# A change to a kernel

A Trainium2 kernel in Tile. Each change is traced through the code before it is run; then its result is given, and at the end why.

## The inputs

From the reference program:

~~~python
D_MODEL = 1024
BATCH = 1
SEQ = 256
DEPTH = 1
N_MIXERS = 4
RMS_EPS = 1e-6
N_MOD = 6
SB_HEADS = 16
SB_HEAD_DIM = D_MODEL // SB_HEADS
SB_QBLOCK = 128
GLA_HEADS = 4
GLA_DK = D_MODEL // (2 * GLA_HEADS)
GLA_DV = D_MODEL // GLA_HEADS
GLA_GATE_RANK = 16
GLA_GATE_TAU = 16.0
GLA_CHUNK = 64
GLA_IN = 2 * GLA_HEADS * GLA_DK + 2 * GLA_HEADS * GLA_DV + GLA_GATE_RANK
CONV_WIDTH = 3
DIL_PATTERNS = ((128, 1), (512, 4), (2048, 16))
DIL_GROUPS = len(DIL_PATTERNS)
DIL_HEADS = 8
DIL_HEAD_DIM = 64
DIL_QBLOCK = 128
MOE_GROUPS = 4
MOE_PER_GROUP = 8
MOE_EXPERTS = MOE_GROUPS * MOE_PER_GROUP
MOE_TOPK = 2
MOE_D_FF = D_MODEL // 2
MOE_BLOCK = 128
N_SB = (DEPTH + 3) // N_MIXERS
N_GLA = (DEPTH + 2) // N_MIXERS
N_CONV = (DEPTH + 1) // N_MIXERS
N_DIL = DEPTH // N_MIXERS
DEPTH_2 = 2
HEAD_DIM = 64
Q_BLOCK = 128
NEG_INF = -1e30
A_HEADS = 8
A_LATENT = 256
IDX_HEADS = 8
IDX_DIM = 64
TOPK_MAX = 256
B_HEADS = 4
C_HEADS = 16
REL_BUCKETS = 32
REL_MAX_DIST = 128
PEER_HEADS = 8
def setup_inputs(seed=0):
    out = dict(first_inputs(seed))
    for name, value in second_inputs(seed + 1).items():
        if name != "x":
            out[name + "_2"] = value
    return out
def setup_inputs(seed=0):
    import zlib
    import numpy as np
    out = dict(_drawn_inputs(seed))
    spreads = {}
    factors = {'ada_b': 3.432,
     'norm_g': 3.775,
     'moe_b_grp': 8.0,
     'moe_b_exp': 8.0,
     'norm_mix_2': 5.2,
     'norm_ffn_2': 4.685,
     'norm_final_2': 2.81,
     'a_kv_norm_2': 8.0,
     'b_subln_2': 8.0}
    for name, (base, spread) in spreads.items():
        noise = np.random.default_rng([zlib.crc32(name.encode()), seed]).standard_normal(out[name].shape)
        drawn = base * np.exp(spread * noise) if base else spread * noise
        out[name] = __import__('jax').numpy.asarray(drawn.astype(out[name].dtype))
    for name, factor in factors.items():
        out[name] = (out[name] * factor).astype(out[name].dtype)
    return out
~~~

## The kernel

This version passes the check below. Parts that the changes do not touch are left out, as marked.

~~~python
from contextlib import ExitStack
import numpy as np
import concourse.bass as bass
import concourse.bacc as bacc
import concourse.tile as tile
from concourse import mybir
F32 = mybir.dt.float32
F32R = mybir.dt.float32r
BF16 = mybir.dt.bfloat16
U32 = mybir.dt.uint32
I32 = mybir.dt.int32
AF = mybir.ActivationFunctionType
ALU = mybir.AluOpType
AX = mybir.AxisListType
PSUM = bass.MemoryType.PSUM
DRAM = bass.MemoryType.DRAM
P = 128
T = 256
D = 1024
NC = 8
EPS = 1e-6
NEG = -1e30
LOW = -3e38
SLOT = 2048
SB_H = 16
NE = 32
FF = 512
CAP = 64
EC = 4
EV_QI, EV_KI, EV_CKV, EV_QA, EV_QB, EV_KB, EV_VB = 0, 512, 640, 904, 1416, 1928, 2440
NT = 128
N_SPILL = 64
CONST = ["anti", "ge", "cum", "m_sb", "m_c"]
SMALL = [("ident", P), ("iota", P), ("one", P), ("strict", P), ("c1", 8), ("c2", 8), ("ng0", 8), ("ng1", 8), ("nm0", 8), ("nm1", 8),
         ("nf0", 8), ("nf1", 8), ("moe_br", 36), ("bf", 16), ("ab1", 48), ("ab2", 48), ("ab3", 48)]
SMALL_N = sum(w for _, w in SMALL)
class Ctx:
    pass
def const_arrays():
# ... lines 40 to 61 left out
    bucket = np.where(delta >= 0, bucket, 32)
    buckets = (np.arange(33)[:, None] == bucket[None, :]).astype(np.float32)
    return fixed, {"k_consts": consts, "k_buckets": buckets}
def setup(tc, ctx, aps):
    k = Ctx()
    k.tc, k.nc, k.a = tc, tc.nc, aps
    nc = tc.nc
    k.n, k.flip, k.lo = 0, False, ("dve", "pool", "dve", "pool")
    k.set, k.load, k.users = None, None, []
    k.bg, k.bgn = [], 0
    k.const = ctx.enter_context(tc.tile_pool(name="const", bufs=1))
    k.small = ctx.enter_context(tc.tile_pool(name="small", bufs=4))
    k.dram = ctx.enter_context(tc.tile_pool(name="dram", bufs=1, space=DRAM))
    k.xd = k.dram.tile([P, 2, D], F32, name="x_dram")
    k.gd = [k.dram.tile([P, D], F32, name=f"gate_dram{l}") for l in range(2)]
    k.g1d = k.dram.tile([P, D], F32, name="g1_dram")
    k.hh = k.const.tile([P, NC, T], F32R, name="hh")
    k.hl = k.const.tile([P, NC, T], F32R, name="hl")
    sm = k.const.tile([P, SMALL_N], F32, name="smalls")
    nc.sync.dma_start(sm, aps["k_small"])
    off = 0
    for n, w in SMALL:
        setattr(k, n, sm[:, off:off + w])
        off += w
    return k
def load_consts(k, pool):
    kc = tmp(k, pool, [P, len(CONST) * P], "kc", bufs=1)
    k.nc.sync.dma_start(kc, k.a["k_consts"])
    for i, n in enumerate(CONST):
        setattr(k, n, kc[:, i * P:(i + 1) * P])
def banks(k, name, **tags):
    k.tags = tags
    return k.tc.tile_pool(name="ps" + name, bufs=1, space=PSUM)
def bank(k, tag="w"):
    k.n += 1
    return k.pp.tile([P, 512], F32, name=f"{tag}{k.n}", tag=tag, bufs=k.tags[tag])
def wtile(k, shape, name, pool=None):
    k.n += 1
    n = int(np.prod(shape))
    t = (pool or k.ws).tile([P, k.slot], F32, name=f"{name}{k.n}", tag="ws")
    v = t[:, :n]
    if len(shape) == 2:
        v = v.rearrange("p (a b) -> p a b", a=shape[0])
    return v
def tmp(k, pool, shape, name, dt=F32, tag=None, bufs=None):
    k.n += 1
    return pool.tile(shape, dt, name=f"{name}{k.n}", tag=tag or name, bufs=bufs)
def split(k, pool, src, name, lo_eng="dve", bufs=2):
    nc = k.nc
    shape = list(src.shape)
    hi = tmp(k, pool, shape, name + "h", F32R, bufs=bufs)
    lo = tmp(k, pool, shape, name + "l", F32R, bufs=bufs)
    nc.scalar.copy(hi, src)
    if lo_eng == "dve":
        nc.vector.tensor_tensor(lo, src, hi, ALU.subtract)
    else:
        nc.gpsimd.tensor_tensor(lo, src, hi, ALU.subtract)
    return hi, lo
def load_split(k, w, c0, n, name):
    t = wtile(k, (NC, n), name)
    k.nc.sync.dma_start(t, w[:, c0:c0 + n].rearrange("(c p) n -> p c n", p=P))
    advance(k, k.bgn)
    out = []
    for q in range(4):
        hi, lo = split(k, k.wsp, t[:, 2 * q:2 * q + 2, :], "wsp", k.lo[q], bufs=4)
        out += [(hi[:, c, :], lo[:, c, :]) for c in range(2)]
    return out
def mm3(k, out, lhs, rhs, st):
    mm = k.nc.tensor.matmul
    mm(out, lhs[0], rhs[0], start=st, stop=True, skip_group_check=True)
    mm(out, lhs[0], rhs[1], start=False, stop=True, skip_group_check=True)
    mm(out, lhs[1], rhs[0], start=False, stop=True, skip_group_check=True)
SETS = {AF.Exp: "natural_log_exp_and_others", AF.Ln: "natural_log_exp_and_others", AF.Silu: "silu_and_others"}
def after(k, ins, prev):
    k.tc.add_manual_dep(ins.ins, prev.ins.name,
                        mybir.DependencyInfo(mybir.DependencyClass.NoSync, mybir.DependencyReason.DATA),
                        reason="table set order")
def act(k, out, in_, func, exact=False, **kw):
    want = "natural_log" if exact else SETS[func]
    if k.set != want:
        ld = k.nc.scalar.preload_act_table_set(want)
        for p in k.users:
            after(k, ld, p)
        k.set, k.load, k.users = want, ld, []
    ins = k.nc.scalar.activation(out, in_, func, **kw)
    after(k, ins, k.load)
    k.users.append(ins)
    return ins
def silu_cond(k, pool, c_cols, n, name):
    ca = pool.tile([P, NC, n], F32, name=name)
    k.nc.vector.memset(ca, 0.0)
    act(k, ca[:, :, 0], c_cols, AF.Silu)
    return ca
def ada_vec(k, l, v, rows=None, pe=False, part=4, get=None):
    nc = k.nc
    cond, w, bias, mod = k.cond[l], k.a[f"ada{l}"], k.ab[l], k.mod[l]
    for n in range(2):
        n0 = v * D + n * 512
        bcol = bias[:, v * NC + 4 * n:v * NC + 4 * n + 4]
        acc = tmp(k, k.aw, [P, 512], "adaacc", bufs=1)
        ps = bank(k, "a") if pe else None
        for kc in range(NC):
            if kc % part == 0:
                if kc:
                    yield
                wt = get() if get else wtile(k, (part, 512), "ada")
                nc.sync.dma_start(wt, w[kc * P:(kc + part) * P, n0:n0 + 512].rearrange("(c p) n -> p c n", p=P))
            c = kc % part
            if pe:
# ... lines 171 to 178 left out
        ps = bank(k)
# ... lines 180 to 194 left out
def advance(k, n=None):
    while k.bg and (n is None or n > 0):
        if next(k.bg[0], 0) == 0:
            k.bg.pop(0)
        elif n is not None:
            n -= 1
# ... lines 201 to 215 left out
def row_rstd(k, x, scratch):
    nc = k.nc
    ss = tmp(k, k.small, [P, 2], "rss")
    for th in range(2):
        k.users.append(nc.scalar.activation(scratch[:, th, :], x[:, th, :], AF.Square, accum_out=ss[:, th:th + 1]))
    return rstd_of(k, ss, D, [P, 2], "rrow")
def norm_T(k, g, sc, sh, pre=None):
    nc = k.nc
    gs = tmp(k, k.small, [P, NC], "ngs")
    nc.vector.scalar_tensor_tensor(gs, sc, 1.0, g, op0=ALU.add, op1=ALU.mult)
    xs = tmp(k, k.nw, [P, 2, D], "xs", bufs=1)
    r = row_rstd(k, k.x, xs)
    if pre is not None:
        gb = tmp(k, k.nw, [P, D], "gb", bufs=1)
        nc.sync.dma_start(gb, pre.partition_broadcast(P))
        ss = tmp(k, k.small, [P, 2], "rsg")
        for th in range(2):
            nc.vector.tensor_mul(k.x[:, th, :], k.x[:, th, :], gb)
            k.users.append(nc.scalar.activation(xs[:, th, :], k.x[:, th, :], AF.Square, accum_out=ss[:, th:th + 1]))
        nc.vector.tensor_mul(ss, ss, r)
        nc.vector.tensor_mul(ss, ss, r)
        r1, r = r, rstd_of(k, ss, D, [P, 2], "rrow2")
        nc.vector.tensor_mul(r, r, r1)
    for th in range(2):
        nc.vector.tensor_scalar_mul(xs[:, th, :], k.x[:, th, :], r[:, th:th + 1])
    if pre is not None:
        for th in range(2):
            nc.scalar.activation(k.x[:, th, :], k.x[:, th, :], AF.Copy, scale=r1[:, th:th + 1])
    for dp in range(4):
        ps = bank(k)
        for j in range(2):
            for th in range(2):
                nc.tensor.transpose(ps[:, j * T + th * P:j * T + th * P + P],
                                    xs[:, th, (2 * dp + j) * P:(2 * dp + j + 1) * P], k.ident)
        for j in range(2):
            dc = 2 * dp + j
            h = tmp(k, k.nw, [P, T], "hT", bufs=3)
            nc.scalar.activation(h, ps[:, j * T:(j + 1) * T], AF.Identity, bias=sh[:, dc:dc + 1], scale=gs[:, dc:dc + 1])
            nc.vector.tensor_copy(k.hh[:, dc, :], h)
            nc.vector.tensor_tensor(k.hl[:, dc, :], h, k.hh[:, dc, :], ALU.subtract)
    return gs, xs
def proj_psum(k, w, c0, n=256):
    parts = load_split(k, w, c0, n, "wT")
    ps = bank(k)
    for kc in range(NC):
        hi, lo = parts[kc]
        for i in range(n // P):
            cs = slice(i * P, (i + 1) * P)
            mm3(k, ps[:, i * T:(i + 1) * T], (hi[:, cs], lo[:, cs]), (k.hh[:, kc, :], k.hl[:, kc, :]), kc == 0 and i == 0)
    return ps[:, :n // P * T]
def proj_T(k, w, c0, n, dst, scale=1.0):
    src = proj_psum(k, w, c0, n).rearrange("p (m t) -> p m t", t=T)
    k.nc.scalar.activation(dst, src, AF.Copy, scale=scale)
def proj_rows(k, w, c0, n, dst):
    nc = k.nc
    parts = load_split(k, w, c0, n, "wR")
    ps = bank(k)
    for kc in range(NC):
        for th in range(2):
            ts = slice(th * P, (th + 1) * P)
            mm3(k, ps[:, th * 256:th * 256 + n], (k.hh[:, kc, ts], k.hl[:, kc, ts]), parts[kc], kc == 0 and th == 0)
    nc.scalar.copy(dst, ps.rearrange("p (h n) -> p h n", h=2)[:, :, :n])
def few_psum(k, pool, w, c0, n):
    nc = k.nc
    parts = load_split(k, w, c0, n, "wF")
    pt = bank(k)
    for kc in range(NC):
        mm3(k, pt[:n, :T], parts[kc], (k.hh[:, kc, :], k.hl[:, kc, :]), kc == 0)
    rT = tmp(k, pool, [n, T], f"few{n}", bufs=1)
    nc.scalar.copy(rT, pt[:n, :T])
    ps = bank(k)
    for th in range(2):
        nc.tensor.transpose(ps[:, th * n:(th + 1) * n], rT[:, th * P:(th + 1) * P], k.ident[:n, :n])
    return ps[:, :2 * n]
def out_proj(k, oT, w, gate):
    nc = k.nc
    for q in range(4):
        parts = load_split(k, w, q * 256, 256, "wO")
        ps = bank(k)
# ... lines 295 to 303 left out
def evac_split(k, pair, i, src):
    k.nc.scalar.copy(pair[0][:, i, :], src)
    k.nc.vector.tensor_tensor(pair[1][:, i, :], src, pair[0][:, i, :], ALU.subtract)
def acc_to_x(k, acc, gate, pool):
    nc = k.nc
    for th in range(2):
        for n in range(2):
            y = tmp(k, pool, [P, 512], "ya", bufs=2)
            nc.vector.tensor_mul(y, acc[th][n], gate[:, n * 512:(n + 1) * 512])
            nc.vector.tensor_add(k.x[:, th, n * 512:(n + 1) * 512], k.x[:, th, n * 512:(n + 1) * 512], y)
def final_norm(k, gvec, dst):
    nc = k.nc
    r = row_rstd(k, k.x, tmp(k, k.nw, [P, 2, D], "xs", bufs=1))
    gb = tmp(k, k.nw, [P, D], "gb", bufs=1)
    nc.sync.dma_start(gb, gvec.partition_broadcast(P))
    for th in range(2):
        nc.vector.scalar_tensor_tensor(dst[:, th, :], k.x[:, th, :], r[:, th:th + 1], gb, op0=ALU.mult, op1=ALU.mult)
def masks(k, pool):
    for n in ("ident", "m_sb", "m_c"):
        t = tmp(k, pool, [P, P], n + "_b", BF16, bufs=1)
        k.nc.vector.tensor_copy(t, getattr(k, n))
        setattr(k, n + "_b", t)
def sb_attention(k, gate, between):
    nc, a = k.nc, k.a
    w = a["sb_w_in"]
    with k.tc.tile_pool(name="sb", bufs=2) as pool:
        qT = pool.tile([P, 8, T], F32, name="sb_qT", tag="sb_q", bufs=1)
        kT = pool.tile([P, 8, T], F32, name="sb_kT", tag="sb_k", bufs=1)
        v = pool.tile([P, 2, D], F32, name="sb_v", bufs=1)
        e = pool.tile([P, SB_H, 384], F32, name="sb_e", bufs=1)
        zs = pool.tile([P, SB_H, 384], F32, name="sb_z", bufs=1)
        mm = lambda o, l, r, st, **kw: nc.tensor.matmul(o, l, r, start=st, stop=True, skip_group_check=True, **kw)
        for g in range(4):
            proj_T(k, w, g * 256, 256, qT[:, 2 * g:2 * g + 2, :], scale=0.125)
            proj_T(k, w, D + g * 256, 256, kT[:, 2 * g:2 * g + 2, :])
            for h in range(4 * g, 4 * g + 4):
                pr, b = h // 2, 64 * (h % 2)
                z = bank(k, "s")
                mm(z[:, :T], kT[b:b + 64, pr, :P], qT[b:b + 64, pr, :], True)
                mm(z[:, T:T + P], kT[b:b + 64, pr, P:], qT[b:b + 64, pr, P:], False)
                mm(z[:, :P], k.ident_b, k.m_sb_b, False)
                mm(z[:, T:T + P], k.ident_b, k.m_sb_b, False)
                nc.vector.tensor_scalar_min(e[:, h, :], z[:, :384], 40.0)
                nc.scalar.copy(zs[:, h, :], z[:, :384])
            act(k, e[:, 4 * g:4 * g + 4, :], e[:, 4 * g:4 * g + 4, :], AF.Exp)
        for g in range(8):
            act(k, e[:, 2 * g:2 * g + 2, :], e[:, 2 * g:2 * g + 2, :], AF.Ln, exact=True, bias=1.0)
        oT = [pool.tile([P, 8, T], F32R, name=f"sb_oT{i}", tag=t, bufs=1) for i, t in enumerate(("sb_q", "sb_k"))]
        for g in range(4):
            proj_rows(k, w, 2 * D + g * 256, 256, v[:, :, g * 256:(g + 1) * 256])
            for pr in range(2 * g, 2 * g + 2):
                po = bank(k, "o")
                for j in range(2):
                    h, b = 2 * pr + j, 64 * j
                    sp = e[:, h, :]
                    nc.vector.tensor_tensor(sp, zs[:, h, :], sp, ALU.max)
                    c = bank(k, "s")
                    mm(c[:, :T], k.ge, sp[:, :T], True)
                    mm(c[:, P:T], k.one, sp[:, T:], False)
                    mm(c[:, T:T + P], k.ge, sp[:, T:], False)
                    nc.vector.tensor_tensor(zs[:, h, :], zs[:, h, :], c[:, :384], ALU.subtract)
                    at = sp
                    act(k, at, zs[:, h, :], AF.Exp)
                    vh = slice(h * 64, (h + 1) * 64)
                    mm(po[b:b + 64, :T], v[:, 0, vh], at[:, :T], True, tile_position=(0, b))
                    mm(po[b:b + 64, P:T], v[:, 1, vh], at[:, T:], False, tile_position=(0, b))
                evac_split(k, oT, pr, po[:, :T])
        between()
        out_proj(k, oT, a["sb_w_out"], gate)
def moe_route(k, pool):
    nc, a = k.nc, k.a
    ps = few_psum(k, pool, a["moe_wr"], 0, 36)
    one = lambda shape, name, dt=F32: tmp(k, pool, shape, name, dt, bufs=1)
# ... lines 377 to 382 left out
    for th in range(2):
# ... lines 384 to 401 left out
    for th in range(2):
# ... lines 403 to 425 left out
    M = one([P, 2, NE], "moeM")
# ... lines 427 to 430 left out
    pr = bank(k)
    mm = lambda o, l, r, st: nc.tensor.matmul(o, l, r, start=st, stop=True, skip_group_check=True)
# ... lines 433 to 444 left out
def moe_round(k, pool, Wd, rk, gs, sh, xs, gate):
    nc, a = k.nc, k.a
    acc = [[bank(k, "o") for n in range(2)] for th in range(2)]
    for ch in range(NE // EC):
        S = tmp(k, pool, [P, 2, EC, CAP], "moeS", F32R)
        Sw = tmp(k, pool, [P, 2, EC, CAP], "moeSw")
        es = slice(ch * EC, (ch + 1) * EC)
        for th in range(2):
# ... lines 453 to 464 left out
        for pr in range(EC // 2):
            e0 = ch * EC + pr * 2
            ws = {}
            for nm in ("g", "u"):
                for j in range(2):
                    for hf in range(2):
                        t = wtile(k, (4, FF), "moe" + nm)
                        nc.sync.dma_start(t, a["moe_" + nm][e0 + j, hf * 512:(hf + 1) * 512, :].rearrange(
                            "(c p) f -> p c f", p=P))
                        ws[nm, j, hf] = t
            for j in range(2):
                for hf in range(2):
                    t = wtile(k, (2, D), "moed", k.ws2)
                    nc.sync.dma_start(t, a["moe_d"][e0 + j, hf * 256:(hf + 1) * 256, :].rearrange(
                        "(c p) f -> p c f", p=P))
                    ws["d", j, hf] = t
            pgu = {}
            for nm in ("g", "u"):
                pgu[nm] = bank(k)
                for kc in range(NC):
                    for j in range(2):
                        c0 = pr * P + j * CAP
                        nc.tensor.matmul(pgu[nm][j * CAP:(j + 1) * CAP, :], hg[:, kc, c0:c0 + CAP],
                                         ws[nm, j, kc // 4][:, kc % 4, :], start=kc == 0, stop=kc == NC - 1,
                                         skip_group_check=True, tile_position=(0, j * CAP))
            sg = tmp(k, pool, [P, FF], "moesg")
# ... lines 491 to 498 left out
            for th in range(2):
                nc.tensor.transpose(pw[:, th * P:(th + 1) * P],
                                    Sw[:, th].rearrange("p e c -> p (e c)")[:, pr * P:(pr + 1) * P], k.ident)
            SwT = tmp(k, pool, [P, 2, P], "moeSwT")
            nc.scalar.copy(SwT.rearrange("p h t -> p (h t)"), pw[:, :T])
            od = tmp(k, pool, [P, 2, 512], "moeod")
            for n in range(2):
                po = bank(k)
                for kc in range(4):
                    for j in range(2):
                        nc.tensor.matmul(po[j * CAP:(j + 1) * CAP, :], aT[:, kc, j * CAP:(j + 1) * CAP],
                                         ws["d", j, kc // 2][:, kc % 2, n * 512:(n + 1) * 512],
                                         start=kc == 0, stop=kc == 3, skip_group_check=True,
                                         tile_position=(0, j * CAP))
                if n == 0:
                    nc.vector.tensor_copy(od[:, n, :], po)
                else:
                    nc.scalar.copy(od[:, n, :], po)
            first, last = ch == 0 and pr == 0, ch == NE // EC - 1 and pr == EC // 2 - 1
            for th in range(2):
                for n in range(2):
                    nc.tensor.matmul(acc[th][n], SwT[:, th, :], od[:, n, :], start=first, stop=last)
    acc_to_x(k, acc, gate, pool)
def moe(k, gs, sh, xs_f, gate, ahead):
    nc = k.nc
    with k.tc.tile_pool(name="moe", bufs=2) as pool:
        M, Wd, rk, cnt = moe_route(k, pool)
        xs = split(k, pool, xs_f, "moexs", bufs=1)
        cm = tmp(k, pool, [P, 1], "moecm", bufs=1)
        nc.vector.tensor_reduce(cm, cnt, AX.X, ALU.max)
        over = tmp(k, pool, [P, 3], "moeover", bufs=1)
        for r in range(3):
            nc.vector.tensor_scalar(over[:, r:r + 1], cm, float(CAP * (r + 1)), None, op0=ALU.is_gt)
        rounds = tmp(k, pool, [P, 1], "moerounds", bufs=1)
        nc.vector.tensor_reduce(rounds, over, AX.X, ALU.add)
        ri = tmp(k, pool, [P, 1], "moeri", I32, bufs=1)
        nc.vector.tensor_copy(ri, rounds)
        moe_round(k, pool, Wd, rk, gs, sh, xs, gate)
        ahead()
        nr = nc.values_load(ri[0:1, 0:1], min_val=0, max_val=3)
        with k.tc.For_i(0, nr, 1):
            nc.vector.tensor_scalar_add(rk, rk, -float(CAP))
            moe_round(k, pool, Wd, rk, gs, sh, xs, gate)
    k.set, k.users = None, []
WIN = (slice(T, T + P), slice(0, T))
def scores(k, q, kk, bias=None, mask=None):
    mm = lambda o, l, r, st: k.nc.tensor.matmul(o, l, r, start=st, stop=True, skip_group_check=True)
    ps = bank(k, "s")
    mm(ps[:, :T], q[:, P:], kk, True)
    mm(ps[:, T:T + P], q[:, :P], kk[:, :P], False)
    if bias is not None:
        mm(ps[:, :T], k.ident, bias, False)
        mm(ps[:, T:T + P], k.ident, bias[:, P:], False)
    if mask is not None:
        mm(ps[:, P:T], k.ident_b, mask, False)
        mm(ps[:, T:T + P], k.ident_b, mask, False)
    return ps
def exps(k, e, src):
    nc = k.nc
    m, z, zi = (tmp(k, k.small, [P, 2], n) for n in ("smm", "smz", "smi"))
    for th in range(2):
        nc.vector.tensor_reduce(m[:, th:th + 1], src[:, WIN[th]], AX.X, ALU.max, negate=True)
    for th in range(2):
        act(k, e[:, WIN[th]], src[:, WIN[th]], AF.Exp, bias=m[:, th:th + 1], accum_out=z[:, th:th + 1])
    nc.vector.reciprocal(zi, z)
    return zi
def transpose_probs(k, pool, e, name):
    nc = k.nc
    pt = bank(k, "t")
    nc.tensor.transpose(pt[:, :P], e[:, T:T + P], k.ident)
    nc.tensor.transpose(pt[:, P:2 * P], e[:, :P], k.ident)
    nc.tensor.transpose(pt[:, 2 * P:3 * P], e[:, P:T], k.ident)
    pT = tmp(k, pool, [P, 384], name)
    nc.scalar.copy(pT, pt[:, :384])
    return pT
def pipelined(n, first, second):
    prev = None
    for h in range(n + 1):
        cur = first(h) if h < n else None
        if h:
            second(h - 1, prev)
        prev = cur
def even_mixer(k, gate, between):
    nc, a = k.nc, k.a
    w = a["ev_in"]
    mm = lambda o, l, r, st, **kw: nc.tensor.matmul(o, l, r, start=st, stop=True, skip_group_check=True, **kw)
    with k.tc.tile_pool(name="ev", bufs=2) as pool:
        one = lambda shape, name, dt=F32: tmp(k, pool, shape, name, dt, bufs=1)
        lv = one([P, 4, 64], "lv")
        nc.sync.dma_start(lv.rearrange("p a b -> p (a b)"), a["lam"].partition_broadcast(P))
        lp = one([P, 2, 64], "lp")
        nc.vector.tensor_mul(lp, lv[:, 0::2, :], lv[:, 1::2, :])
# ... lines 591 to 596 left out
        for g in range(2):
            proj_T(k, w, EV_QI + g * 256, 256, qi[:, 2 * g:2 * g + 2, :], scale=0.125)
        ki = one([P, 1, T], "ki")
        proj_T(k, w, EV_KI, P, ki)
        rb = one([33, 12], "rb")
        nc.vector.memset(rb, NEG)
        nc.sync.dma_start(rb[:32, :], a["rel_bias"])
        bk = tmp(k, pool, [33, 512], "bk", tag="osq", bufs=1)
        nc.sync.dma_start(bk, a["k_buckets"])
        pu = bank(k)
        mm(pu[:12, :], rb, bk, True)
        us = one([12, 512], "us")
        nc.vector.tensor_copy(us, pu[:12, :])
        ud = k.dram.tile([12, 512], F32, name="u_dram")
        nc.sync.dma_start(ud, us)
        wi = one([P, 2, 8], "wi")
        nc.vector.tensor_scalar_mul(wi.rearrange("p h n -> p (h n)"), few_psum(k, pool, w, EV_CKV + 256, 8), 8.0 ** -0.5)
        ckv = one([P, 2, 256], "ckv")
        proj_rows(k, w, EV_CKV, 256, ckv)
        isc = one([P, 2, T], "isc")
        for th in range(2):
            n = P * (th + 1)
            for h in range(8):
# ... lines 620 to 624 left out
                if h == 0:
                    nc.vector.tensor_scalar_mul(isc[:, th, :n], r[:, :n], wi[:, th, h:h + 1])
                else:
                    nc.vector.scalar_tensor_tensor(isc[:, th, :n], r[:, :n], wi[:, th, h:h + 1], isc[:, th, :n],
                                                   op0=ALU.mult, op1=ALU.add)
            nc.vector.tensor_add(isc[:, th, th * P:n], isc[:, th, th * P:n], k.m_c)
        mb = one([P, 384], "mb")
        for th in range(2):
            n = P * (th + 1)
            cur = isc[:, th, :n]
            for r in range(8):
                m8 = tmp(k, k.small, [P, 8], "m8")
                nc.vector.max(m8, cur)
                nxt = tmp(k, pool, [P, T], "selw", bufs=2)[:, :n]
                nc.vector.match_replace(nxt, m8, cur, LOW)
                cur = nxt
            nc.vector.tensor_scalar(mb[:, WIN[th]], cur, -2e38, NEG, op0=ALU.is_gt, op1=ALU.mult)
        H = one([P, 12, T], "hank")
        for g in range(2):
            hk = wtile(k, (6, T), "hk")
            nc.sync.dma_start(hk, bass.AP(ud.tensor, ud.offset + 6 * g * 512, [[1, P], [512, 6], [1, T]]))
            for i in range(3):
                ps = bank(k)
                mm(ps, k.anti, hk[:, 2 * i:2 * i + 2, :], True)
                j = 6 * g + 2 * i
                nc.scalar.copy(H[:, j:j + 2, :], ps.rearrange("p (h t) -> p h t", h=2))
        qb, kb = one([P, 4, T], "qb"), one([P, 4, T], "kb")
        vb = one([P, 2, 512], "vb")
        for g in range(2):
            gs = slice(2 * g, 2 * g + 2)
            proj_T(k, w, EV_QB + g * 256, 256, qb[:, gs, :], scale=0.125)
            proj_T(k, w, EV_KB + g * 256, 256, kb[:, gs, :])
            proj_rows(k, w, EV_VB + g * 256, 256, vb[:, :, g * 256:(g + 1) * 256])
        kvn = one([P, 256], "kvn")
        nc.sync.dma_start(kvn, a["kvn"].partition_broadcast(P))
        ss = one([P, 2], "kvss")
        for th in range(2):
            junk = tmp(k, pool, [P, 256], "kvj", bufs=1)
            nc.scalar.activation(junk, ckv[:, th, :], AF.Square, accum_out=ss[:, th:th + 1])
        r = rstd_of(k, ss, 256, [P, 2], "kvr")
        kvT = one([P, 2, T], "kvT")
        pk = bank(k)
        for th in range(2):
            nc.vector.scalar_tensor_tensor(ckv[:, th, :], ckv[:, th, :], r[:, th:th + 1], kvn, op0=ALU.mult, op1=ALU.mult)
            for c in range(2):
                nc.tensor.transpose(pk[:, c * T + th * P:c * T + th * P + P], ckv[:, th, c * P:(c + 1) * P], k.ident)
        nc.scalar.copy(kvT.rearrange("p c s -> p (c s)"), pk)
        between()
        oT = [one([P, 8, T], f"ev_oT{i}", F32R) for i in range(2)]
        ob = [bank(k, "o") for th in range(2)]
        def diff_probs(h):
            es, bias = [], H[:, 8 + h, :]
            for j in range(2):
                qj, kj = qb[64 * j:64 * j + 64, h, :], kb[64 * j:64 * j + 64, h, :]
                e = tmp(k, pool, [P, 384], "ebd", bufs=4)
                if j == 0:
                    ps = scores(k, qj, kj, bias)
                    zi = exps(k, e, ps)
                else:
                    ps = scores(k, qj, kj)
                    nc.vector.tensor_tensor(e[:, :T], ps[:, :T], bias, ALU.add)
                    nc.vector.tensor_tensor(e[:, T:], ps[:, T:384], bias[:, P:], ALU.add)
                    zi = exps(k, e, e)
                    nc.vector.tensor_scalar_mul(zi, zi, nlam)
                es.append((e, zi))
            (e0, z0), (e1, z1) = es
            for th in range(2):
                nc.vector.tensor_scalar_mul(e1[:, WIN[th]], e1[:, WIN[th]], z1[:, th:th + 1])
                nc.vector.scalar_tensor_tensor(e0[:, WIN[th]], e0[:, WIN[th]], z0[:, th:th + 1], e1[:, WIN[th]],
                                               op0=ALU.mult, op1=ALU.add)
            return e0
        def diff_out(h, e):
            pT = transpose_probs(k, pool, e, "pTb")
            cs = slice(h * P, (h + 1) * P)
            mm(ob[0][:, cs], pT[:, :P], vb[:, 0, cs], h == 0)
            mm(ob[1][:, cs], pT[:, P:T], vb[:, 0, cs], h == 0)
            mm(ob[1][:, cs], pT[:, T:], vb[:, 1, cs], False)
        pipelined(4, diff_probs, diff_out)
        qa = one([P, 4, T], "qa")
        for g in range(2):
            proj_T(k, w, EV_QA + g * 256, 256, qa[:, 2 * g:2 * g + 2, :], scale=0.125)
        ukv = one([P, 2, 2, 512], "ukv")
        for i, n in enumerate(("w_uk", "w_uv")):
            nc.sync.dma_start(ukv[:, i], a[n].rearrange("(c p) n -> p c n", p=P))
        ka, va = one([P, 4, T], "ka"), one([P, 2, 512], "va")
        for g in range(2):
            ps = bank(k)
            for i in range(2):
                pr = 2 * g + i
                for c in range(2):
                    mm(ps[:, i * T:(i + 1) * T], ukv[:, 0, c, pr * P:(pr + 1) * P], kvT[:, c, :], i == 0 and c == 0)
            nc.scalar.copy(ka[:, 2 * g:2 * g + 2, :], ps.rearrange("p (m t) -> p m t", m=2))
        for th in range(2):
            ps = bank(k)
            for c in range(2):
                mm(ps, kvT[:, c, th * P:(th + 1) * P], ukv[:, 1, c, :], c == 0)
            nc.scalar.copy(va[:, th, :], ps)
        sub = one([P, P], "subln")
        nc.sync.dma_start(sub, a["subln"].partition_broadcast(P))
        oss = one([P, 2, 4], "oss")
        orow = one([P, 2, 4, P], "orow")
        for th in range(2):
            nc.scalar.copy(orow[:, th].rearrange("p h e -> p (h e)"), ob[th])
            sq = tmp(k, pool, [P, 4, P], "osq", bufs=1)
            nc.scalar.activation(sq, orow[:, th], AF.Square)
            nc.vector.tensor_reduce(oss[:, th, :], sq, AX.X, ALU.add)
        r = rstd_of(k, oss, P, [P, 2, 4], "obr")
        nc.vector.tensor_scalar_mul(r, r, 1.0 - (0.8 - 0.6))
        for th in range(2):
# ... lines 734 to 736 left out
        def diff_T(g):
            pt = bank(k)
            for j in range(2):
                for th in range(2):
                    nc.tensor.transpose(pt[:, j * T + th * P:j * T + th * P + P], orow[:, th, 2 * g + j, :], k.ident)
            for j in range(2):
                evac_split(k, oT, 4 + 2 * g + j, pt[:, j * T:(j + 1) * T])
        def sel_probs(h):
            bm = tmp(k, pool, [P, 384], "bm")
            nc.gpsimd.tensor_tensor(bm[:, :T], mb[:, :T], H[:, h, :], ALU.add)
            nc.gpsimd.tensor_tensor(bm[:, T:], mb[:, T:], H[:, h, P:], ALU.add)
            b = 64 * (h % 2)
            ps = scores(k, qa[b:b + 64, h // 2, :], ka[b:b + 64, h // 2, :])
            e = tmp(k, pool, [P, 384], "ebd", bufs=4)
            nc.vector.tensor_tensor(e, ps[:, :384], bm, ALU.add)
            zi = exps(k, e, e)
            for th in range(2):
                nc.vector.tensor_scalar_mul(e[:, WIN[th]], e[:, WIN[th]], zi[:, th:th + 1])
            return e
        po = [None]
        def sel_out(h, e):
            pT = transpose_probs(k, pool, e, "pTb")
            b = 64 * (h % 2)
            if b == 0:
                po[0] = bank(k, "o")
            vh = slice(h * 64, (h + 1) * 64)
            mm(po[0][b:b + 64, :T], va[:, 0, vh], pT[:, :T], True, tile_position=(0, b))
            mm(po[0][b:b + 64, P:T], va[:, 1, vh], pT[:, T:], False, tile_position=(0, b))
            if b:
                evac_split(k, oT, h // 2, po[0][:, :T])
            if h in (3, 5):
                diff_T((h - 3) // 2)
# ... lines 769 to 771 left out
def odd_mixer(k, gate, between):
    nc, a = k.nc, k.a
    w = a["od_in"]
    mm = lambda o, l, r, st, **kw: nc.tensor.matmul(o, l, r, start=st, stop=True, skip_group_check=True, **kw)
    with k.tc.tile_pool(name="od", bufs=2) as pool:
        one = lambda shape, name, dt=F32: tmp(k, pool, shape, name, dt, bufs=1)
# ... lines 778 to 783 left out
        ps = few_psum(k, pool, w, 3 * D, 16).rearrange("p (h n) -> p h n", h=2)
# ... lines 785 to 800 left out
        for th in range(2):
# ... lines 802 to 818 left out
            def probs(i):
                h = 4 * g + i
                ps = scores(k, qT[:, h, :], kT[:, h, :], mask=k.m_c_b)
                e = tmp(k, pool, [P, 384], "ebd", bufs=4)
                zi = exps(k, e, ps)
                for th in range(2):
                    nc.vector.tensor_scalar_mul(e[:, WIN[th]], e[:, WIN[th]], zi[:, th:th + 1])
                return e
            def out(i, e):
                h, b = 4 * g + i, 64 * (i % 2)
                pT = transpose_probs(k, pool, e, "pTb")
                if b == 0:
                    po[0] = bank(k, "o")
                vh = slice(h * 64, (h + 1) * 64)
                mm(po[0][b:b + 64, :T], v[:, 0, vh], pT[:, :T], True, tile_position=(0, b))
                mm(po[0][b:b + 64, P:T], v[:, 1, vh], pT[:, T:], False, tile_position=(0, b))
                if b:
                    evac_split(k, oT, h // 2, po[0][:, :T])
# ... lines 837 to 839 left out
def peer_route(k, l, idx):
    nc, a = k.nc, k.a
    with ExitStack() as st:
        pool = st.enter_context(k.tc.tile_pool(name=f"route{l}", bufs=1))
        k.ws, k.slot = st.enter_context(k.tc.tile_pool(name=f"rws{l}", bufs=3)), 2048
        k.wsp = st.enter_context(k.tc.tile_pool(name=f"rwsp{l}", bufs=2))
        one = lambda shape, name, dt=F32: tmp(k, pool, shape, name, dt, bufs=1)
# ... lines 847 to 859 left out
        for th in range(2):
# ... lines 861 to 905 left out
        for th in range(2):
# ... lines 907 to 910 left out
def peer(k, l):
    nc, a = k.nc, k.a
    spill = k.dram.tile([N_SPILL, P, T], F32, name=f"peer_a{l}")
# ... lines 914 to 916 left out
    with k.tc.tile_pool(name=f"peer{l}", bufs=2) as pool, k.tc.tile_pool(name=f"pws{l}", bufs=4) as wp:
# ... lines 918 to 920 left out
        k.bg = [ada_vec(k, l + 1, 5, k.gd[l], part=2, get=get)]
        if l == 0:
            k.bg += [ada_vec(k, 2, v, part=2, get=get) for v in (1, 0, 4, 3)] + [ada_vec(k, 2, 2, k.g1d, part=2, get=get)]
        def stream(src):
            k.n += 1
            t = wp.tile([P, D], F32, name=f"pst{k.n}", tag="pst")
            if src is not None:
                nc.sync.dma_start(t, src)
            return t
        def act_tile(i):
            ps = bank(k, "u")
            u = stream(a[f"pu{l}"][i]).rearrange("p (c e) -> p c e", c=NC)
            for hf in range(2):
                uh, ul = split(k, pool, u[:, hf * 4:(hf + 1) * 4, :], "pu", lo_eng="pool", bufs=3)
                for c in range(4):
                    dc = hf * 4 + c
                    mm3(k, ps[:, :T], (uh[:, c, :], ul[:, c, :]), (k.hh[:, dc, :], k.hl[:, dc, :]), dc == 0)
            A = tmp(k, pool, [P, T], "peerA", bufs=3)
            nc.scalar.activation(A, ps[:, :T], AF.Gelu_apprx_tanh)
            return A
        peer_route(k, l, idx)
        with k.tc.tile_pool(name=f"peerg{l}", bufs=1) as gpool:
            G = gpool.tile([P, NT, T], F32, name=f"G{l}")
# ... lines 944 to 957 left out
            def get(i):
                if i >= N_SPILL:
                    return act_tile(i)
                A = tmp(k, pool, [P, T], "peerA", bufs=3)
                nc.sync.dma_start(A, spill[i])
                return A
            order = list(range(N_SPILL, NT)) + list(range(N_SPILL))
            nxt = get(order[0])
            for m, i in enumerate(order):
                advance(k, 1)
                A = nxt
                if m + 1 < NT:
                    nxt = get(order[m + 1])
                nc.vector.tensor_mul(A, A, G[:, i, :])
                wh, wl = split(k, pool, A, "pw", bufs=3)
                v = stream(a[f"pv{l}"][i])
                for n in range(2):
                    vs = split(k, pool, v[:, n * 512:(n + 1) * 512], "pv", bufs=3)
                    for th in range(2):
                        ts = slice(th * P, (th + 1) * P)
                        mm3(k, acc[th][n], (wh[:, ts], wl[:, ts]), vs, m == 0)
    k.x = k.xst.enter_context(k.tc.tile_pool(name=f"x{l + 1}", bufs=1)).tile([P, 2, D], F32, name=f"x_res{l + 1}")
    with k.tc.tile_pool(name=f"pend{l}", bufs=2) as pool:
        gate = tmp(k, pool, [P, D], "pgate", bufs=1)
        nc.sync.dma_start(k.x, k.xd)
        nc.sync.dma_start(gate, k.gd[l])
        acc_to_x(k, acc, gate, pool)
    outer.close()
    k.set, k.users = None, []
class Section:
    def __init__(self, k, name, slots, **tags):
        self.k, self.name, self.slots, self.tags = k, name, slots, tags
    def __enter__(self):
        k, self.st = self.k, ExitStack()
        open_ = lambda n, b: self.st.enter_context(k.tc.tile_pool(name=self.name + n, bufs=b))
        k.pp = self.st.enter_context(banks(k, self.name, **self.tags))
        k.work, k.wsp, k.aw = open_("work", 2), open_("wsp", 2), open_("aw", 2)
        if self.slots:
            k.ws, k.slot = open_("ws", self.slots), SLOT
        return k
    def __exit__(self, *e):
        return self.st.__exit__(*e)
def program(k, out):
    nc, a, tc = k.nc, k.a, k.tc
    norm = lambda n: tc.tile_pool(name="nw" + n, bufs=2)
    k.ab = (k.ab1, k.ab2, k.ab3)
    k.mod = [k.const.tile([P, 48], F32, name=f"mod{i}") for i in range(3)]
    k.xst = ExitStack()
    k.x = k.xst.enter_context(tc.tile_pool(name="x0", bufs=1)).tile([P, 2, D], F32, name="x_res")
    nc.sync.dma_start(k.x, a["x"].rearrange("(h p) d -> p h d", p=P))
    with tc.tile_pool(name="wsa", bufs=6) as k.ws, tc.tile_pool(name="gatea", bufs=1) as gp:
        k.slot = SLOT
        cond2 = silu_cond(k, k.const, k.c2, 1, "cond2")
        k.cond = (silu_cond(k, gp, k.c1, 32, "cond1"), cond2, cond2)
        g2 = gp.tile([P, D], F32, name="g2a")
        with Section(k, "a", 0, w=2, s=3, o=2, a=1):
            g1 = tmp(k, k.work, [P, D], "g1", bufs=1)
            load_consts(k, k.work)
            masks(k, k.work)
            k.bg = [ada_vec(k, 0, 1, pe=True), ada_vec(k, 0, 0, pe=True)]
            advance(k)
            with norm("a") as k.nw:
                norm_T(k, k.ng0, k.mod[0][:, 8:16], k.mod[0][:, 0:8])
            k.bg = [ada_vec(k, 0, 2, g1), ada_vec(k, 0, 4), ada_vec(k, 0, 3), ada_vec(k, 0, 5, g2),
                    ada_vec(k, 1, 1), ada_vec(k, 1, 0)]
            k.bgn = 2
            sb_attention(k, g1, lambda: advance(k))
            k.bgn = 0
        with Section(k, "e", 0, w=4, o=4), tc.tile_pool(name="ws2", bufs=4) as k.ws2, norm("e") as k.nw:
            gs, xs = norm_T(k, k.ng1, k.mod[0][:, 32:40], k.mod[0][:, 24:32])
            moe(k, gs, k.mod[0][:, 24:32], xs, g2, lambda: None)
    for l in range(2):
        mod = k.mod[l + 1]
        with Section(k, f"m{l}", 5, w=2, s=3, t=1, o=2):
            g1 = tmp(k, k.work, [P, D], "g1", bufs=1)
            load_consts(k, k.work)
            masks(k, k.work)
            with norm(f"m{l}") as k.nw:
                norm_T(k, (k.nm0, k.nm1)[l], mod[:, 8:16], mod[:, 0:8], a["final_g"] if l == 0 else None)
            if l == 0:
                k.bg = [ada_vec(k, 1, 2, g1), ada_vec(k, 1, 4), ada_vec(k, 1, 3)]
                k.bgn = 1
            else:
                nc.sync.dma_start(g1, k.g1d)
            (even_mixer, odd_mixer)[l](k, g1, lambda: None)
            advance(k)
            k.bgn = 0
            nc.sync.dma_start(k.xd, k.x)
            with norm(f"f{l}") as k.nw:
                norm_T(k, (k.nf0, k.nf1)[l], mod[:, 32:40], mod[:, 24:32])
        k.xst.close()
        peer(k, l)
    with norm("end") as k.nw:
        o = tmp(k, k.nw, [P, 2, D], "fin", bufs=1)
        final_norm(k, a["norm_final"], o)
        nc.sync.dma_start(out.rearrange("(h p) d -> p h d", p=P), o)
    k.xst.close()
def host_inputs(i):
    f = {n: np.asarray(v) for n, v in i.items()}
    ev = f["even_w_in_2"][0]
    qa, ckv, qi, ki, wi, qb, kb, vb = np.split(ev, np.cumsum([512, 256, 512, 64, 8, 512, 512])[:7], axis=1)
    cols = lambda v: v.reshape(-1, P).T
    a = {
        "x": f["x"][0],
# ... lines 1062 to 1068 left out
        "norm_final": f["norm_final_2"],
        "ev_in": np.concatenate([qi, ki, ki, ckv, wi, qa, qb, kb, vb], axis=1),
        "ev_out": f["even_w_out_2"][0], "kvn": f["a_kv_norm_2"][0],
        "w_uk": f["a_w_uk_2"][0].reshape(256, 512),
# ... lines 1073 to 1076 left out
    for l in range(2):
        a[f"pq{l}"] = f["peer_w_q_2"][l]
        a[f"pk{l}"] = f["peer_sub_keys_2"][l].transpose(2, 0, 1).reshape(P, 2 * P)
        a[f"pu{l}"] = f["peer_u_2"][l].reshape(NT, P, NC, P).transpose(0, 3, 2, 1).reshape(NT, P, NC * P)
        a[f"pv{l}"] = f["peer_v_2"][l].reshape(NT, P, D)
    fixed, consts = const_arrays()
    a.update(consts)
    rows = lambda v: np.broadcast_to(v, (P, v.shape[-1]))
    small = dict(fixed, c1=cols(f["c"][0]), c2=cols(f["c_2"][0]),
                 ng0=cols(f["norm_g"][0, 0]), ng1=cols(f["norm_g"][0, 1]),
                 nm0=cols(f["norm_mix_2"][0]), nm1=cols(f["norm_mix_2"][1]),
                 nf0=cols(f["norm_ffn_2"][0]), nf1=cols(f["norm_ffn_2"][1]),
# ... lines 1089 to 1091 left out
    a["k_small"] = np.concatenate([small[n] for n, _ in SMALL], axis=1)
    return {n: np.ascontiguousarray(v) for n, v in a.items()}
def kernel(**inputs):
    from concourse.bass_utils import run_bass_kernel_spmd
    nc = bacc.Bacc("TRN2", target_bir_lowering=False, num_devices=1)
    arrays = host_inputs(inputs)
    aps = {n: nc.dram_tensor("in_" + n, v.shape, mybir.dt.from_np(v.dtype), kind="ExternalInput").ap()
           for n, v in arrays.items()}
    out = nc.dram_tensor("out_0", (T, D), F32, kind="ExternalOutput").ap()
    with tile.TileContext(nc) as tc, ExitStack() as ctx:
        k = setup(tc, ctx, aps)
        program(k, out)
    r = run_bass_kernel_spmd(nc, [{"in_" + n: v for n, v in arrays.items()}], core_ids=[0])
    return np.asarray(r.results[0]["out_0"]).reshape(1, T, D)
~~~

## The check

Each version is built for the chip and then run in the instruction-level simulator with its race detector on. The run must end, and the outputs must be finite and agree with the reference within bounds. A version can fail by a data race, a semaphore race, a deadlock, NaN or inf, wrong values, a read of memory that it has not written, or a refusal by the build. The simulator fills memory that was never written with NaN and refuses most reads of bytes that still belong to an earlier tile. Tile gives a tile its slot at its first write; tiles of one tag take their slots in the order in which the code first writes them, while other ready work may be reordered; a deadlock over slots is found when the kernel is built.

## Change 1, to the kernel above

~~~diff
--- before.py
+++ after.py
@@ -68,7 +68,7 @@
     nc = tc.nc
     k.n, k.flip, k.lo = 0, False, ("dve", "pool", "dve", "pool")
     k.set, k.load, k.users = None, None, []
-    k.bg, k.bgn = [], 0
+    k.bg, k.bgn, k.ahead = [], 0, []
     k.const = ctx.enter_context(tc.tile_pool(name="const", bufs=1))
     k.small = ctx.enter_context(tc.tile_pool(name="small", bufs=4))
     k.dram = ctx.enter_context(tc.tile_pool(name="dram", bufs=1, space=DRAM))
@@ -117,9 +117,12 @@
     else:
         nc.gpsimd.tensor_tensor(lo, src, hi, ALU.subtract)
     return hi, lo
-def load_split(k, w, c0, n, name):
+def load(k, w, c0, n, name):
     t = wtile(k, (NC, n), name)
     k.nc.sync.dma_start(t, w[:, c0:c0 + n].rearrange("(c p) n -> p c n", p=P))
+    return t
+def load_split(k, w, c0, n, name):
+    t = k.ahead.pop(0) if k.ahead else load(k, w, c0, n, name)
     advance(k, k.bgn)
     out = []
     for q in range(4):
@@ -605,7 +608,7 @@
         nc.sync.dma_start(bk, a["k_buckets"])
         pu = bank(k)
         mm(pu[:12, :], rb, bk, True)
-        us = one([12, 512], "us")
+        us = tmp(k, pool, [12, 512], "us", tag="osq", bufs=1)
         nc.vector.tensor_copy(us, pu[:12, :])
         ud = k.dram.tile([12, 512], F32, name="u_dram")
         nc.sync.dma_start(ud, us)
@@ -1005,8 +1008,9 @@
     k.xst = ExitStack()
     k.x = k.xst.enter_context(tc.tile_pool(name="x0", bufs=1)).tile([P, 2, D], F32, name="x_res")
     nc.sync.dma_start(k.x, a["x"].rearrange("(h p) d -> p h d", p=P))
-    with tc.tile_pool(name="wsa", bufs=6) as k.ws, tc.tile_pool(name="gatea", bufs=1) as gp:
-        k.slot = SLOT
+    ws = ExitStack()
+    k.ws, k.slot = ws.enter_context(tc.tile_pool(name="wsa", bufs=6)), SLOT
+    with tc.tile_pool(name="gatea", bufs=1) as gp:
         cond2 = silu_cond(k, k.const, k.c2, 1, "cond2")
         k.cond = (silu_cond(k, gp, k.c1, 32, "cond1"), cond2, cond2)
         g2 = gp.tile([P, D], F32, name="g2a")
@@ -1024,11 +1028,14 @@
             sb_attention(k, g1, lambda: advance(k))
             k.bgn = 0
         with Section(k, "e", 0, w=4, o=4), tc.tile_pool(name="ws2", bufs=4) as k.ws2, norm("e") as k.nw:
+            def ahead():
+                k.ahead = [load(k, a["ev_in"], EV_QI + g * 256, 256, "wT") for g in range(2)]
+                k.ahead.append(load(k, a["ev_in"], EV_KI, P, "wT"))
             gs, xs = norm_T(k, k.ng1, k.mod[0][:, 32:40], k.mod[0][:, 24:32])
-            moe(k, gs, k.mod[0][:, 24:32], xs, g2, lambda: None)
+            moe(k, gs, k.mod[0][:, 24:32], xs, g2, ahead)
     for l in range(2):
         mod = k.mod[l + 1]
-        with Section(k, f"m{l}", 5, w=2, s=3, t=1, o=2):
+        with Section(k, f"m{l}", (0, 6)[l], w=2, s=3, t=1, o=2):
             g1 = tmp(k, k.work, [P, D], "g1", bufs=1)
             load_consts(k, k.work)
             masks(k, k.work)
@@ -1045,6 +1052,7 @@
             nc.sync.dma_start(k.xd, k.x)
             with norm(f"f{l}") as k.nw:
                 norm_T(k, (k.nf0, k.nf1)[l], mod[:, 32:40], mod[:, 24:32])
+        ws.close()
         k.xst.close()
         peer(k, l)
     with norm("end") as k.nw:
~~~

### Trace

1. The diff, hunk by hunk.
 - `setup` adds the list `k.ahead`, empty.
 - `load_split` is divided. `load` takes a `wtile` (tag "ws") and starts its DMA. `load_split` pops a tile from `k.ahead` if one is there.
 - `us` ([12, 512]) moves from its own tag to tag "osq", bufs=1, shared with `bk` and `sq`.
 - Pool `wsa` (6 slots of 8192 bytes) now lives in the ExitStack `ws`, no longer in the `with`.
 - `ahead()` starts three loads of `ev_in` (QI g=0, QI g=1, KI) between the first MoE round and the `For_i`.
 - Section `m0` gets slots 0 (it keeps `wsa`) and section `m1` gets 6 instead of 5.
 - `ws.close()` comes before `k.xst.close()`.

2. Names. `load(k, ...)` is a module function and `k.load` is an attribute holding the table load, so they do not collide. `k.ahead` is created in `setup`, before any `load_split`. `moe` calls `ahead()` once, outside the loop, with no arguments, and the closure takes none. Closed.

3. Do the popped tiles match their consumers? The list is [QI+0 with n=256, QI+256 with n=256, KI with n=128]. `moe_route` calls `few_psum` and so `load_split`, but before `ahead()`, when the list is empty. After the loop comes `norm_T`, which calls no `load_split`. The first printed calls in `even_mixer` are `proj_T(k, w, EV_QI + g * 256, 256, ...)` for g=0 and g=1, then `proj_T(k, w, EV_KI, P, ki)`. Order, widths and matrix agree. Shapes are (8, 256) = 2048 and (8, 128) = 1024 floats against a slot of 2048. The fourth call, `few_psum(... EV_CKV + 256, 8)`, finds an empty list and loads for itself. Part of `moe_round` and six lines of `even_mixer` before the QI loop are left out; no printed line there takes from the list.

4. Does the dynamic loop starve? The three tiles are held from before the loop until `split` reads them in `m0`, leaving 6 - 3 = 3 slots. One pair in `moe_round` takes eight tiles in the order g(0,0), g(0,1), g(1,0), g(1,1), then u likewise, all requested ahead of the matmuls. By hand:
 - Slots hold g(0,0), g(0,1), g(1,0). The DMA for g(1,1) waits.
 - The g matmuls for kc=0..3 read `ws[nm, j, 0]`, so g(0,0) and g(1,0). Both are resident, so these run and end the use of two tiles.
 - g(1,1) and u(0,0) take those slots. kc=4..7 read g(0,1) and g(1,1), both resident; they run and free two slots.
 - u(0,1) and u(1,0) enter beside u(0,0). u kc=0..3 need u(0,0) and u(1,0), both resident. Then u(1,1) enters and kc=4..7 finish.
 With two free slots the first g step would never have g(1,0); with three it proceeds. Middle pair, for example ch=4, pr=0: its g(0,0), g(0,1) and g(1,0) take slots freed by the previous u, with the same pattern. Last pair, ch=7, pr=1: all slots come free before the iteration ends.

5. Does the sync queue close a cycle? The `moed` loads use `k.ws2` with 4 slots and sit behind the u loads. The u loads wait only for g and u matmuls, which need no `moed` tile of the same pair. The next pair's loads wait for this pair's matmuls, which precede them on PE. `hg` comes from lines left out in part; no printed line draws another "ws" tile in a round. No cycle is found.

6. Can the three loads overwrite round-one weights, or be lost over the back edge? They take slots after the first round's tiles in code order, each once its readers are done. Tile tracks those reads, and the readers in `m0` wait on the DMA. The loop body never names these tiles, and their slots are not free to it. If `nr` is 0 nothing changes. The DMA source is a kernel input that nobody writes. Closed.

7. Section `m0` with slots 0. `k.ws` is still `wsa`, since only `Section` with slots or `peer_route` reassigns it, and `k.slot` is 2048. In the first `load_split`, `advance(k, 1)` draws an `ada_vec` tile of (4, 512) = 2048 floats while three are held; three other slots exist and each drains through its own multiplies. `hk` at (6, 256) = 1536 fits.

8. `us` on tag "osq". Writes in code order: `bk` (DMA), `us` (`tensor_copy` from `pu`), `sq`. `us` reuses the slot after `mm(pu[:12, :], rb, bk, True)` has read `bk`, and the copy needs that matmul anyway. `sq` waits for the DMA `us` -> `ud`, which waits for nothing later. All three are 2048 bytes per partition. `hk` reads `ud` as before. Closed.

9. Pool lifetimes. Opening order is x0, wsa, gatea; gatea closes, `m0` opens and closes, then `ws.close()`, then `k.xst.close()`: last in, first out. At l=1 `ws.close()` acts on an empty stack. `peer` for l=0 opens after `wsa` is gone, so its large G tile (128 KiB) has the former space.

10. Space in `m0` during `even_mixer`, in bytes per partition. The Trainium skill gives about 208 KiB usable, 212992.
 - const: 16384 + 3088 + 576 + 32 = 20080. x: 8192. wsa: 49152. work: 4096 + 2560 + 768 = 7424. wsp: 2 * 4 * 2048 = 16384. `adaacc`: 2048. Sum 103280.
 - ev: lv/lp 1536, qi 4096, ki 1024, rb and wi about 128, osq 2048, few8 1024, ckv 2048, isc 2048, mb 1536, selw 2048, hank 12288, qb/kb 8192, vb 4096, kvn 1024, kvj 1024, kvT 2048, oT 16384, ebd 6144, pTb 3072, qa 4096, ukv 8192, ka/va 8192, subln 512, orow 4096, bm 3072, small ones about 64. Sum 100032.
 - Together 203312, leaving 9680 for the `small` pool (about 2.5 KiB), the `r` tile (about 2 KiB) and unseen tiles. Net growth over the passing code is 8192 - 2048 = 6144. The sum fits with about 5 KiB for what is unseen.

11. Space in `m1` grows by 8192. The shapes of `odd_mixer` are left out in part, so that total cannot be formed. It remains the residual risk, beside the unseen part of step 10.

12. Weighing. Slot starvation in the MoE loop was the riskiest suspicion; it closes on `ws[nm, j, kc // 4]`, which needs only tiles 1 and 3 of each four before slots are freed, with three slots left. The riskiest new access is the read of the prefetched tiles after the loop, closed by the pop order in `load_split` matching the two QI calls and the KI call. Space is the only open doubt, and the printed lines show it fitting in `m0`. The forecast is that the version passes.

Verdict before the run: it passes the check (chance of passing: 80 in 100).

### Result

The version deadlocked.

~~~text
DeadlockException: Deadlock detected!
Tile moeg825_4250 (needed by I-4178, BassTileLoopBlock from kernel.py::542) is waiting for a slot of tag 'ws' of pool 'wsa' (bufs=6); only 3 of that tag's slots are held (by wT807_4158, wT808_4160, wT809_4162), but this control-flow block can't start until as many are free as its body uses.
If the tiles on a line above must be live at the same time, raise bufs= for their tag or give some of them another tag.
  line 1109, in kernel: with tile.TileContext(nc) as tc, ExitStack() as ctx:
~~~

## Trying a fix

The message says that the `For_i` block cannot start: pool `wsa` has bufs=6, and wT807, wT808 and wT809 hold three slots. Those are the three loads of `ahead()`, called before the loop and read by `load_split` only after it. The body's `moe_round` draws eight "ws" tiles per pair, so it uses all six slots, and the block wants them free before it starts. The readers that would free three come behind the block: a cycle. Step 4 counted slots inside the body, but not this entry rule. The change set it off by passing `ahead` in place of `lambda: None`. A repair must leave the six slots free at loop entry. A second pool would add up to 24576 bytes against step 10's 9680; drawing the tiles after the loop adds none.

~~~diff
--- before.py
+++ after.py
@@ -538,9 +538,9 @@
         nc.vector.tensor_copy(ri, rounds)
         moe_round(k, pool, Wd, rk, gs, sh, xs, gate)
-        ahead()
         nr = nc.values_load(ri[0:1, 0:1], min_val=0, max_val=3)
         with k.tc.For_i(0, nr, 1):
             nc.vector.tensor_scalar_add(rk, rk, -float(CAP))
             moe_round(k, pool, Wd, rk, gs, sh, xs, gate)
+        ahead()
     k.set, k.users = None, []
 WIN = (slice(T, T + P), slice(0, T))
~~~

At loop entry no tile of tag "ws" outlives its readers, so all six slots can come free. The three loads then follow the loop but still precede the `norm_T` of `m0` in the code, and the pops keep their order. In `m0` three slots remain for the tiles of `ada_vec`. The patch adds no bytes. The remaining risk is space that the deadlock may have hidden: 6144 more bytes in `m0` and 8192 more in `m1`, whose total rests on left-out lines. Chance of passing: 86 in 100.

The patched version passed the check.

The run confirms that the kernel builds and passes once `ahead()` follows the loop; it was not run on a chip. The patch cures the fault for the check. It gives up starting the three loads before the loop, so they can no longer overlap round one, but keeps them ahead of `norm_T` in `m0`. A separate pool for them would also leave the six slots free, but it takes space. The hunks for `us` and `m1` were not tested alone.

## Why change 1 failed

The rule comes from the message: a control-flow block whose body, like this one with tag "ws", names none of a tag's earlier tiles cannot start until as many slots of that tag are free as its body uses. The block waits for the holders of the others, and their release waits for reads that follow the block. Before the change `lambda: None` held nothing across the loop, so all six slots could come free at its entry.

On a chip. The build stops while the instructions are being ordered, so no program exists and nothing reaches a chip.

The trace in hindsight. Step 4 went wrong. It asked the right question, "Does the dynamic loop starve?", then ran the body as straight-line code in which matmuls free slots one by one: "with three it proceeds". It assumed, without checking, that a `For_i` takes slots tile by tile. Step 5 ended with "No cycle is found" after looking only at the order of loads and matmuls, and missed the cycle between the block's entry and the readers after it. Step 6 held that "their slots are not free to it", but did not ask whether the block could then start. Step 12 closed the risk on `ws[nm, j, kc // 4]`, which only governs order inside the body.

The printed code showed the danger: three tiles of tag "ws" first written before `For_i`, their readers after it, and a body drawing more than six of that same tag. The patched version removes it by moving one call, with no slot added. Step 10's sum in `m0` plays no part in the deadlock.

To carry over. When tiles written before a control-flow block, such as a `For_i`, are still read after it, check whether its body draws from the same pool and tag. The body needs the slots it uses at entry, so count bufs minus the tiles held across the block that the body never names against that use, not against a straight-line trace of the body. The use is counted in slots, so it is never more than bufs, however many tiles the body draws.
